# A change to a kernel

A Trainium2 kernel in raw Bass for eight cores. Each change is traced through the code before it is run; then its result is given, and at the end why.

## The inputs

From the reference program:

~~~python
D_MODEL = 1024
BATCH = 1
SEQ = 1024
DEPTH = 1
CHUNK = 64
N_META = 16
N_HEADS = 8
HEAD_DIM = 64
V_HEAD_DIM = 2 * HEAD_DIM
QK_COLS = N_HEADS * 2 * HEAD_DIM
ATTN_WIDTH = N_HEADS * V_HEAD_DIM
ROPE_DIMS = HEAD_DIM // 4
ROPE_THETA = 500000.0
Q_BLOCK = 128
NEG_INF = -1e30
CONV_WIDTH = D_MODEL
CONV_K = 31
SPLIT_IDX = [QK_COLS, 2 * QK_COLS, 2 * QK_COLS + ATTN_WIDTH,
             2 * QK_COLS + ATTN_WIDTH + 2 * CONV_WIDTH]
IN_COLS = 2 * QK_COLS + ATTN_WIDTH + 2 * CONV_WIDTH + 2 * D_MODEL
PEER_HEADS = 8
PEER_KEYS = 128
PEER_N = PEER_KEYS * PEER_KEYS
PEER_DKEY = 256
PEER_TOPK = 16
PEER_TOKEN_BLOCK = 128
LN_EPS = 1e-5
DEEPNORM_ALPHA = (2 * DEPTH) ** 0.25
DEEPNORM_BETA = (8 * DEPTH) ** -0.25
kernel_name = "hybrid_diffattn_conformer_peer_block"
~~~

The reference program's inputs, by name, type and shape, before any split over the cores:

~~~text
x: float32 [1, 1024, 1024]
meta: float32 [16, 1024]
ln_in_g: float32 [1024]
ln_in_b: float32 [1024]
w_in: float32 [1, 1024, 7168]
b_in: float32 [1, 7168]
lambda_q1: float32 [1, 64]
lambda_k1: float32 [1, 64]
lambda_q2: float32 [1, 64]
lambda_k2: float32 [1, 64]
subln_g: float32 [1, 128]
w_attn_proj: float32 [1, 1024, 1024]
dw_kernel: float32 [1, 31, 1024]
dw_bias: float32 [1, 1024]
conv_ln_g: float32 [1, 1024]
conv_ln_b: float32 [1, 1024]
w_conv_proj: float32 [1, 1024, 1024]
b_conv_proj: float32 [1, 1024]
w_out: float32 [1, 1024, 1024]
b_out: float32 [1, 1024]
ln1_g: float32 [1, 1024]
ln1_b: float32 [1, 1024]
peer_wq: float32 [1, 1024, 2048]
peer_subkeys: float32 [1, 8, 2, 128, 128]
peer_u: float32 [1, 16384, 1024]
peer_v: float32 [1, 16384, 1024]
ln2_g: float32 [1, 1024]
ln2_b: float32 [1, 1024]
~~~

## The kernel

This version passes the check below. Parts that the changes do not touch are left out, as marked.

~~~python
import math
import concourse.bass as bass
from concourse import mybir
F32 = mybir.dt.float32
F32R = mybir.dt.float32r
U32 = mybir.dt.uint32
ACT = mybir.ActivationFunctionType
ALU = mybir.AluOpType
AX = mybir.AxisListType
CORES = 8
P = 128
D = 1024
KD = D // P
T = 1024
M = 16
L = T + M
CHUNK = 64
HEADS = 8
HD = 64
ROT = HD // 8
TAPS = 31
PAD = TAPS - 1
# ... lines 23 to 25 left out
TILES = T // P + 1
BANK = 512
# ... lines 28 to 34 left out
META = PAD + T
# ... lines 36 to 62 left out
class Ring:
    def __init__(self):
        self.raw, self.hi, self.lo, self.landed, self.made = [], [], [], [], []
        self.raw_before, self.parts_before = [], []
        last, loads = dict(LENT), {}
        for i in range(CHUNKS):
# ... lines 69 to 71 left out
            self.raw.append(r), self.hi.append(h), self.lo.append(r)
# ... lines 73 to 80 left out
class Chain:
    def __init__(self, eng, sem):
        self.eng, self.sem, self.n = eng, sem, 0
    def mark(self, ins):
        ins.then_inc(self.sem, 1)
        self.n += 1
        return self.n
    def then(self, ins):
        self.eng.wait_ge(self.sem, self.mark(ins))
def row(ap, n=P):
    return ap.rearrange("(o d) -> o d", o=1).to_broadcast([n, ap.shape[0]])
def tile_cols(t):
    if t == TILES - 1:
        return META, M
    return OWN + t * P, P
def encoder_block(nc, A, out):
    def sem(name):
        return nc.alloc_semaphore(name=name)
    base = 16512
    def place(name, shape, at, dt=F32):
        return nc.alloc_sbuf_tensor_at(name, shape, dt, offset=base + at)
    KB = 1024
# ... lines 103 to 105 left out
    HT = COLS * KD * 4
    KT = X + 2 * HT
    VA = KT + HALF * L * 4
    hT = place("hT", [P, 2, KD, COLS], X, F32R)
    hT_hi, hT_lo = hT[:, 0, :, :], hT[:, 1, :, :]
    kT = place("kT", [P, HALF, L], KT)
    v_sb = place("v_sb", [P, TILES, BANK], VA)
    W = VA + TILES * BANK * 4
    h_own = place("h_own", [P, D], W)
    UP = W + 4 * KB
    u_pad = place("u_pad", [P, KD, PAD + P], UP)
    YC = UP + KD * (PAD + P) * 4
    y_conv = place("y_conv", [P, KD, P], YC)
    MK = YC + 4 * KB
    kmask = place("kmask", [P, L], MK, F32R)
    PR = MK + L * 4
    prob = place("prob", [P, 2, L], PR)
    slot_at = [512 + 4 * KB * j for j in range(16)] + [TAIL + 4 * KB, TAIL + 8 * KB, VA, VA + 4 * KB, VA + 14 * KB, PR + 4 * KB]
# ... lines 124 to 126 left out
    WT = PR + 2 * L * 4
# ... lines 128 to 136 left out
    k_tok = place("k_tok", [P, 2, BANK], PR)
    rot = place("rot", [P, 4, 8, ROT], PR + 4 * KB)
    glu_t = place("glu_t", [P, 2, PAD + P], YC)
    glu_a = place("glu_a", [P, 2, PAD + P], YC + 1280)
    glu_parts = place("glu_parts", [P, 2, PAD + P], YC + 2560)
    prod = [place("prod0", [P, 4, P], PR + 5 * KB), place("prod1", [P, 4, P], QT + 4 * KB)]
# ... lines 143 to 146 left out
    tg = [beside(f"tg{g}", KD + g) for g in range(4)]
    cd = [beside(f"cd{f}", KD + 4 + f) for f in range(2)]
    v_bias = [beside(f"v_bias{f}", KD + 6 + f) for f in range(2)]
    zT_hi, zT_lo = (x[:, :, 704:704 + P] for x in (hT_hi, hT_lo))
# ... lines 151 to 154 left out
    z = place("z", [P, KD, P], YC)
    o_sq = place("o_sq", [P, 2, HALF, P], YC)
# ... lines 157 to 167 left out
    h1T_hi = place("h1T_hi", [P, KD, P], TAIL + 4 * KB, F32R)
    h1T_lo = place("h1T_lo", [P, KD, P], TAIL + 8 * KB, F32R)
# ... lines 170 to 174 left out
    h1T = place("h1T", [P, KD, P], X + 44 * KB)
# ... lines 176 to 196 left out
    def small(name, shape, dt=F32):
        nonlocal at
        n = 4
        for x in shape[1:]:
            n *= x
        h = place(name, shape, at, dt)
        at += (n + 31) // 32 * 32
        return h
    cos_t = small("cos_t", [P, TILES, ROT])
    sin_t = small("sin_t", [P, TILES, ROT])
# ... lines 207 to 215 stand in the diff
    sub_g = small("sub_g", [P, 2])
    stats = small("stats", [P, 2, 6])
    mv = small("mv", [P, 2, 2])
    std = small("std", [P, 2, 2])
    negmax = small("negmax", [P, 2])
    sums = small("sums", [P, 2, 2])
    rr = small("rr", [P, 2, 2])
    o_ms = small("o_ms", [P, 5, HEADS])
    iota = small("iota", [P, KEYS])
    eps = small("eps", [P, 1])
    ln_sum = small("ln_sum", [P, 2, 3])
    PS = nc.alloc_psum_tensor("ps", [P, 8, BANK], F32)
    raw_in = [sem(f"raw_in{j}") for j in range(SLOTS)]
    hi_made, lo_made, used = sem("hi_made"), sem("lo_made"), sem("used")
    first_in, rope_in, mask_in, param_in = sem("first_in"), sem("rope_in"), sem("mask_in"), sem("param_in")
    qkb_in, vb_in = sem("qkb_in"), sem("vb_in")
    x_first = [sem("x_first0"), sem("x_first1")]
    x_in = [sem("x_in0"), sem("x_in1")]
    x_used, ln_var, ln_std, ln_xn = sem("x_used"), sem("ln_var"), sem("ln_std"), sem("ln_xn")
    ln_tr, ln_hi, ln_lo = sem("ln_tr"), sem("ln_hi"), sem("ln_lo")
    chain, act_chain, eps_set = sem("chain"), sem("act_chain"), sem("eps_set")
# ... lines 237 to 243 stand in the diff
    y_tr, y_ev, y_var, y_std, y_hat = (sem("y_" + x) for x in ("tr", "ev", "var", "std", "hat"))
    z_tr, z_s, z_hi, z_lo = (sem("z_" + x) for x in ("tr", "s", "hi", "lo"))
    tgb_in, cdb_in, ga_ev, ga_th = (sem(x) for x in ("tgb_in", "cdb_in", "ga_ev", "ga_th"))
    o_small, o_var, o_std, o_norm = (sem("o_" + x) for x in ("small", "var", "std", "norm"))
    o_biased = sem("o_biased")
    o_tr, o_hi, o_lo = (sem("o_" + x) for x in ("tr", "hi", "lo"))
    m_done, m_tr, m_hi, m_lo, m_late = (sem("m_" + x) for x in ("done", "tr", "hi", "lo", "late"))
    o_late = sem("o_late")
    ln1_in, r_var, r_std, h1_done = (sem(x) for x in ("ln1_in", "r_var", "r_std", "h1_done"))
    h_tr, h_hi, h_lo, h_all = (sem("h_" + x) for x in ("tr", "hi", "lo", "all"))
    sub_in = sem("sub_in")
    qy_ev, qy_tr, qy_tev, qy_s, qy_sev = (sem("qy_" + x) for x in ("ev", "tr", "tev", "s", "sev"))
    cv_found, cv_exp, picked, p_tr, p_ev = (sem(x) for x in ("cv_found", "cv_exp", "picked", "p_tr", "p_ev"))
    ge, g_mm, g_ev = (sem(x) for x in ("ge", "g_mm", "g_ev"))
    hot_dve, hot_act, hot_bare = (sem(x) for x in ("hot_dve", "hot_act", "hot_bare"))
    vt, cf_done, ch, cl = sem("vt"), sem("cf_done"), sem("ch"), sem("cl")
    ln2_in, f_first, f_var, f_std = (sem(x) for x in ("ln2_in", "f_first", "f_var", "f_std"))
    f_done, f_out = sem("f_done"), sem("f_out")
# ... lines 262 to 271 left out
    def hi(i):
        return part_slot[ring.hi[i]][:, :]
    def lo(i):
        return part_slot[ring.lo[i]][:, :]
# ... lines 276 to 281 left out
    W_AT = [(5, j * P) for j in range(4)] + [(6, P + j * P) for j in range(3)] + [(5, 0), (5, P)]
    W_RUNS = [(0, 4), (4, 3), (7, 2)]
    AHEAD = (2, 2)
    FILL = 7
    def fill_bank(g):
        return FILL if g < len(FILL_GROUPS) - 1 else 4
    def half_tiles(bank, f, n=P):
        return PS[:, bank, :].rearrange("p (k c) -> p k c", k=4)[:, :, 0:n]
    LN_ROWS = [P] * 8 + [PAD + M]
    def ln_cols(j):
# ... lines 292 to 297 stand in the diff
        return b % 3 != 2
    def batch_count(b):
        return len([x for x in range(b + 1) if scaled_by_act(x) == scaled_by_act(b)])
    def fused(x):
        return x % 8 in (3, 6)
    def taps_until(u):
        return 4 * u if u <= TILES else 4 * TILES + 5 * (u - TILES)
    def qkv_first(half):
        return C_QKV2 if half else C_QKV
    def qkv_done(eng, half, u):
        first = qkv_first(half)
        if u == 0:
            eng.wait_ge(used, first + 4)
        elif u == TILES:
            eng.wait_ge(used, first + 8)
        elif u == 2 * TILES:
# ... lines 314 to 319 stand in the diff
        @block.sync
        def _(sp):
            sp.dma_start(xin[:, 0, :], A["x"][0]).then_inc(x_first[0], 16)
            for dst, src in ((ln_g[:, :], row(A["ln_in_g"])), (ln_b[:, :], row(A["ln_in_b"])),
                             (identity[:, :], A["identity"])):
                sp.dma_start(dst, src).then_inc(first_in, 16)
            in_values = min(i for i in range(CHUNKS) if ring.raw[i] >= 18)
# ... lines 327 to 337 left out
            for f in range(2):
                w = slice(f * BANK, f * BANK + BANK)
# ... lines 340 to 343 left out
        def _(pool):
            for dst, src in ((cos_t[:, :, :], A["rope_cos"]), (sin_t[:, :, :], A["rope_sin"])):
                pool.dma_start(dst, src).then_inc(rope_in, 16)
            for j in range(2, TILES):
# ... lines 348 to 350 left out
                else:
                    pool.dma_start(xin[0:PAD + M, j % 2, :], A["halo_meta"]).then_inc(x_in[j % 2], 16)
                if j == 2:
                    pool.dma_start(qk_bias[:, :], row(A["qk_bias"][0])).then_inc(qkb_in, 16)
            for dst, src in ((mask_raw[:, :], A["kmask"]), (qsel_raw[:, :], A["qsel"])):
                pool.dma_start(dst, src).then_inc(mask_in, 16)
            for dst, src in ((chan[:, :, :], A["chan"]), (taps[:, :, :], A["taps"]), (hmask[:, :], A["hmask"]),
# ... lines 358 to 360 left out
                pool.dma_start(dst, src).then_inc(param_in, 16)
# ... lines 362 to 364 left out
            def bias_rows(dst, name, halves, count):
                for g, half_row in zip(halves, dst):
                    pool.dma_start(half_row[:, :], row(A[name][g * BANK:g * BANK + BANK])).then_inc(count, 16)
            bias_rows(tg, "gate_bias", range(4), tgb_in)
            for dst, name, count in ((cd, "b_conv_proj", cdb_in), (v_bias, "v_bias", vb_in), (out_bias, "b_out", ln1_in),
                                     (ln1_g, "ln1_g", ln1_in), (ln1_b, "ln1_b", ln1_in)):
                bias_rows(dst, name, range(2), count)
# ... lines 372 to 374 left out
        def _(pe):
            def three(dst, w_hi, w_lo, x_hi, x_lo, first, last):
                nc.tensor.matmul(dst, w_hi, x_hi, start=first, stop=False)
                nc.tensor.matmul(dst, w_hi, x_lo, start=False, stop=False)
                return nc.tensor.matmul(dst, w_lo, x_hi, start=False, stop=last)
            def project(dst, x_hi, x_lo, first_chunk, quarters=range(4), halves=None):
                for q in quarters:
# ... lines 382 to 385 left out
                    for e in range(2):
                        k = 2 * q + e
                        w = slice(e * BANK, e * BANK + BANK)
                        ins = three(dst, x_hi[:, k, :], x_lo[:, k, :], hi(c)[:, w], lo(c)[:, w], k == 0, k == KD - 1)
                    ins.then_inc(used, 1)
            def whole(dst, xs, c, first, last):
                pe.wait_ge(raw_in[ring.raw[c]], ring.landed[c])
                for e in range(2):
                    ins = nc.tensor.matmul(dst, xs[e], raw(c)[:, e * BANK:e * BANK + BANK], start=first and e == 0,
                                           stop=last and e == 1)
                ins.then_inc(used, 1)
            def turn_half(src, f, banks, done, count):
                pe.wait_ge(done, f + 1)
                for k in range(4):
                    ins = nc.tensor.transpose(PS[:, banks[f], k * P:k * P + P],
                                              src[:, (4 * f + k) * P:(4 * f + k + 1) * P], identity[:, :])
                ins.then_inc(count, 1)
            def turn(src, banks, count):
                for f in range(2):
                    for k in range(4):
                        ins = nc.tensor.transpose(PS[:, banks[f], k * P:k * P + P],
                                                  src[:, (4 * f + k) * P:(4 * f + k + 1) * P], identity[:, :])
                    ins.then_inc(count, 1)
            def turn_ln(j):
                n = LN_ROWS[j]
                src = h_own[:, :] if j == 0 else xn[:, j % 2, :]
# ... lines 412 to 414 left out
                for f in range(2):
                    for k in range(4):
                        ins = nc.tensor.transpose(PS[:, ln_bank(f), k * P:k * P + n],
                                                  src[0:n, (4 * f + k) * P:(4 * f + k + 1) * P], identity[0:n, 0:n])
                    ins.then_inc(ln_tr, 1)
            pe.wait_ge(first_in, 48)
            def glu_piece(x):
# ... lines 422 to 426 left out
                both = PS[:, FILL, 0:2 * n].rearrange("p (s t) -> p s t", s=2)
                for k in range(KD):
                    w = slice(k * P, k * P + P)
                    if k == KD - 1:
                        nc.tensor.matmul(PS[:, FILL, 0:n], lo(c)[:, w], hT_hi[:, k, 0:n], start=False, stop=False)
                    ins = nc.tensor.matmul(both, hi(c)[:, w], hT[:, :, k, 0:n], start=k == 0, stop=k == KD - 1)
                    if k < KD - 1:
                        nc.tensor.matmul(PS[:, FILL, 0:n], lo(c)[:, w], hT_hi[:, k, 0:n], start=False, stop=False)
                ins.then_inc(used, 1)
            own_hi, own_lo = (x[:, :, OWN:OWN + P] for x in (hT_hi, hT_lo))
            def branch_piece(x):
                g, q = divmod(x, 4)
                conv = FILL_GROUPS[g][0] == "conv"
                if g == len(FILL_GROUPS) - 1:
                    pe.wait_ge(at_ex, 4 * HALF)
                elif g and q == 0:
                    pe.wait_ge(ga_ev, g)
                if conv and q == 0:
# ... lines 445 to 457 stand in the diff
                for q in range(4):
                    c = first + q
                    pe.wait_ge(lo_made, ring.made[c])
# ... lines 461 to 466 stand in the diff
                        ins.then_inc(used, 1)
                if not one:
                    ins.then_inc(pj, 1)
            def turn_qk(half, u):
                _, n = tile_cols(unit_tile(u))
                pe.wait_ge(qk_rope, half * 10 + u + 1)
                if u >= 2:
                    pe.wait_ge(tk_ev, half * 10 + u - 1)
# ... lines 475 to 477 left out
                ins.then_inc(tk, 1)
            def scores(half, h):
                g = half * HALF + h
                def run(m, i, at, last):
                    r = slice(m * HD, m * HD + HD)
# ... lines 483 to 500 left out
            def turn_weights(half, h, runs):
# ... lines 502 to 506 left out
                for b in runs:
# ... lines 508 to 510 left out
                    for j in range(j0, j0 + count):
                        n = P if j < TILES - 1 else M
                        bank, at = W_AT[j]
                        ins = nc.tensor.transpose(PS[0:n, bank, at:at + P], prob[:, 1, j * P:j * P + n],
                                                  identity[:, :])
                    ins.then_inc(at_tr, 1)
            def sum_values(half, h):
                g = half * HALF + h
                for j in range(TILES):
                    if j == 0:
                        pe.wait_ge(at_wt, 3 * g + 2)
                    elif j == W_RUNS[2][0]:
                        pe.wait_ge(at_wt, 3 * g + 3)
                    n = P if j < TILES - 1 else M
                    ins = nc.tensor.matmul(PS[:, 6, 0:P], wT[0:n, j, :], v_sb[0:n, j, h * P:h * P + P],
# ... lines 526 to 528 left out
            for half in range(2):
# ... lines 530 to 534 left out
                for u in range(2 * TILES + 1):
                    if half == 0 and 1 <= u <= TILES:
                        if u < TILES:
                            turn_ln(u)
                        pe.wait_ge(ln_lo, 2 * u)
                    qkv_unit(half, u)
                    if half == 1 and u == 2 * TILES - 1:
                        pe.wait_ge(conv_done, 2 * (TAPS - 1))
                        pe.wait_ge(at_oev, HALF)
                        pe.wait_ge(glu_copied, 2 * KD)
# ... lines 545 to 556 stand in the diff
                    turn(y_tok, (5, 6), z_tr)
                fill = branch_piece if half else glu_piece
                ahead = AHEAD[half]
                for x in range(ahead):
                    fill(x)
                for h in range(HALF):
                    if h + 1 < HALF:
# ... lines 564 to 584 left out
            def early(dst, x_hi, x_lo, first_chunk, first, last):
                for e in range(2):
                    c = first_chunk + e
                    pe.wait_ge(lo_made, ring.made[c])
                    for y in range(2):
                        k, w = 2 * e + y, slice(y * BANK, y * BANK + BANK)
                        ins = three(dst, x_hi[:, k, :], x_lo[:, k, :], hi(c)[:, w], lo(c)[:, w], first and k == 0,
                                    last and k == 3)
                    ins.then_inc(used, 1)
            def late(dst, x, first_chunk, first, last):
                for e in range(2):
                    whole(dst, [x[:, 2 * e + y, :] for y in range(2)], first_chunk + e, first and e == 0, last and e == 1)
# ... lines 597 to 657 left out
            for i in range(C_V - C_U):
# ... lines 659 to 668 left out
                elif i == 1:
                    score_query(3)
                elif i == PICKS:
# ... lines 672 to 676 left out
                elif i >= COEFS and i - COEFS in (0, 2):
# ... lines 678 to 680 left out
            def second(i, f):
# ... lines 682 to 684 left out
                w = slice(f * BANK, f * BANK + BANK)
                return three(PS[:, 4 + f, :], c_hi[:, b % 2, j, :], c_lo[:, b % 2, j, :], hi(c)[:, w], lo(c)[:, w],
# ... lines 687 to 700 left out
        def _(act):
            made = 0
            def high(upto):
                nonlocal made
                for i in range(made, min(upto, CHUNKS)):
                    if i in WHOLE:
                        continue
# ... lines 708 to 710 left out
                    nc.scalar.activation(hi(i), raw(i), ACT.Copy).then_inc(hi_made, 1)
                made = max(made, min(upto, CHUNKS))
            c = Chain(act, act_chain)
            def ln_moments(j):
# ... lines 715 to 719 left out
                nc.scalar.activation(mv[0:n, u, 0:1], total, ACT.Copy, scale=1.0 / D)
                c.then(nc.scalar.activation(shift, total, ACT.Copy, scale=-1.0 / D))
                c.then(nc.scalar.activation(xn[0:n, u, :], xin[0:n, u, :], ACT.Square, bias=shift, accum_out=square))
                nc.scalar.activation(std[0:n, u, 1:2], square, ACT.Sqrt, bias=eps[0:n, :],
                                     scale=1.0 / D).then_inc(ln_std, 1)
            def root(j):
                act.wait_ge(ln_var, j + 1)
                n, u = LN_ROWS[j], j % 2
                nc.scalar.activation(std[0:n, u, 1:2], std[0:n, u, 0:1], ACT.Sqrt).then_inc(ln_std, 1)
            def high_ln(j):
# ... lines 730 to 737 stand in the diff
                    act.wait_ge(turned, f + 1)
                    nc.scalar.activation(dst[:, 4 * f:4 * f + 4, :], half_tiles(banks[f], f), ACT.Copy,
                                         scale=scale).then_inc(count, 1)
            def glu_out(j):
                act.wait_ge(glu_sum, 2 * j + 1)
                nc.scalar.activation(glu_t[:, j % 2, :], glu_t[:, j % 2, :], ACT.Tanh,
                                     scale=0.5).then_inc(glu_ev, 1)
            taken = 0
            def tap_products(upto):
                nonlocal taken
                for x in range(taken, min(upto, 2 * TAPS)):
                    if fused(x):
                        continue
# ... lines 751 to 753 left out
                    for y in range(4):
                        j = 4 * q + y
                        src = u_pad[:, j, k:k + P]
                        if k == 0:
                            ins = nc.scalar.activation(y_conv[:, j, :], src, ACT.Identity, bias=chan[:, 2, j:j + 1],
                                                       scale=taps[:, j, 0:1])
                        else:
                            ins = nc.scalar.activation(prod[q][:, y, :], src, ACT.Copy, scale=taps[:, j, k:k + 1])
# ... lines 762 to 771 left out
            def qk_copy(half, u):
                c0, n = tile_cols(unit_tile(u))
                act.wait_ge(tk, half * 10 + u + 1)
                src = half_tiles(4 + u % 2, 0, n)
                if u == 0:
                    nc.scalar.activation(qT[:, :, :], src, ACT.Copy, scale=HD ** -0.5).then_inc(tk_ev, 1)
                else:
                    nc.scalar.activation(kT[:, :, c0 - OWN:c0 - OWN + n], src, ACT.Copy).then_inc(tk_ev, 1)
            def v_copy(half, u):
# ... lines 781 to 787 stand in the diff
                    act.wait_ge(at_mx, 2 * g + 2)
                    act.wait_ge(at_mix, g)
                    if g >= 2:
                        act.wait_ge(at_rr, g - 1)
                else:
                    act.wait_ge(at_tr, 3 * g)
                nc.scalar.activation(prob[:, m, :], S[m], ACT.Exp, bias=negmax[:, m:m + 1],
                                     accum_out=sums[:, g % 2, m:m + 1]).then_inc(at_ex, 1)
            def weights_copy(g, runs):
                for b in runs:
                    j0, count = W_RUNS[b]
                    act.wait_ge(at_tr, 3 * g + b + 1)
                    bank, at = W_AT[j0]
                    full = count if b < 2 else count - 1
                    ins = nc.scalar.activation(wT[:, j0:j0 + full, :].rearrange("p j t -> p (j t)"),
                                               PS[:, bank, at:at + full * P], ACT.Copy)
                    if b == 2:
                        bank, at = W_AT[TILES - 1]
                        ins = nc.scalar.activation(wT[0:M, TILES - 1, :], PS[0:M, bank, at:at + P], ACT.Copy)
# ... lines 807 to 816 left out
            for half in range(2):
# ... lines 818 to 822 left out
                for u in range(2 * TILES + 1):
# ... lines 824 to 835 left out
                    if half == 1 and u == 2 * TILES:
                        for f in range(2):
                            act.wait_ge(y_tr, f + 1)
                            nc.scalar.activation(y_tok[:, f * BANK:f * BANK + BANK], PS[:, 6 + f, :],
                                                 ACT.Copy).then_inc(y_ev, 1)
# ... lines 841 to 844 left out
                    elif u == TILES + 2:
                        act.wait_ge(mask_in, 32)
                        nc.scalar.activation(kmask[:, :], mask_raw[:, :], ACT.Copy).then_inc(mask_made, 1)
                        nc.scalar.activation(qsel[:, :], qsel_raw[:, :], ACT.Copy).then_inc(mask_made, 1)
# ... lines 849 to 858 left out
                if half:
                    for f in range(2):
                        act.wait_ge(z_tr, f + 1)
                        for k in range(4 * f, 4 * f + 4):
                            ins = nc.scalar.activation(z[:, k, :], PS[:, 5 + f, (k % 4) * P:(k % 4 + 1) * P], ACT.Silu,
                                                       bias=chan[:, 4, k:k + 1], scale=chan[:, 3, k:k + 1])
                        ins.then_inc(z_s, 1)
                for h in range(HALF):
# ... lines 867 to 880 left out
                    elif h == 0:
                        act.wait_ge(used, C_FILL)
                        for f in range(2):
                            act.wait_ge(z_s, f + 1)
                            nc.scalar.activation(zT_hi[:, 4 * f:4 * f + 4, :], z[:, 4 * f:4 * f + 4, :],
                                                 ACT.Copy).then_inc(z_hi, 1)
                    elif h == 1:
# ... lines 888 to 891 left out
                    nc.scalar.activation(o_all[:, g, :], PS[:, 6, 0:P], ACT.Copy, scale=rr[:, g % 2, 0:1]).then_inc(at_oev, 1)
# ... lines 893 to 901 left out
            nc.scalar.activation(oT_late[:, :, :], half_tiles(7, 1), ACT.Copy, scale=sub_g[:, 1:2]).then_inc(o_late, 1)
# ... lines 903 to 908 left out
            nc.scalar.activation(mT_late[:, :, :], half_tiles(3, 1), ACT.Copy, scale=0.5).then_inc(m_late, 1)
# ... lines 910 to 913 left out
            def query_copy(g):
# ... lines 915 to 917 left out
                nc.scalar.activation(q_tok[:, g % 2, :], PS[:, g % 2, :], ACT.Copy).then_inc(qy_ev, 1)
            def turned_copy(g):
# ... lines 920 to 922 left out
                nc.scalar.activation(qyT[:, g % 2, :, :], half_tiles(2 + g % 2, 0), ACT.Copy).then_inc(qy_tev, 1)
            def score_copy(g):
                act.wait_ge(qy_s, g + 1)
                nc.scalar.activation(s[:, 4 * g:4 * g + 4, :], half_tiles(4 + g % 2, 0), ACT.Copy).then_inc(qy_sev, 1)
            for g in range(4):
                high(C_QUERY + 4 * g + 8)
                if g == 0:
                    act.wait_ge(h_lo, 2)
                    nc.scalar.activation(h1T[:, :, :], PS[:, 6:8, :].rearrange("p f (k t) -> p (f k) t", t=P),
                                         ACT.Copy).then_inc(h_all, 1)
# ... lines 933 to 937 left out
            def scale_hots(b):
                act.wait_ge(hot_bare, batch_count(b))
                for x in range(BATCH):
                    y = BATCH * b + x
                    ins = nc.scalar.activation(hot2[:, b % 2, x, :], hot2[:, b % 2, x, :], ACT.Copy,
                                               scale=picks[:, 2, y:y + 1])
                ins.then_inc(hot_act, 1)
            def gate_copy(b):
                act.wait_ge(g_mm, b + 1)
                t = BATCH * b
                nc.scalar.activation(gate_tab[:, :, t:t + BATCH], PS[:, b % 2, :].rearrange("p (t a) -> p a t", t=BATCH),
                                     ACT.Copy).then_inc(g_ev, 1)
            def high_coef(b):
# ... lines 951 to 953 left out
                nc.scalar.activation(c_hi[:, b % 2, :, :], gate_tab[:, 4 * b:4 * b + 4, :], ACT.Copy).then_inc(ch, 1)
            for i in range(C_V - C_U):
# ... lines 956 to 964 left out
                elif i == 1:
                    score_copy(3)
                elif i == SEARCH + 24:
                    act.wait_ge(cv_found, 1)
                    nc.scalar.activation(pick[:, 2, :, :], pick[:, 2, :, :], ACT.Exp).then_inc(cv_exp, 1)
                elif i == PICKS:
                    act.wait_ge(p_tr, 1)
                    nc.scalar.activation(picks[:, :, :].rearrange("p j t -> p (j t)"), PS[:, 2, 0:3 * P],
                                         ACT.Copy).then_inc(p_ev, 1)
                elif i in (COEFS + 2, COEFS + 5):
# ... lines 975 to 986 left out
        def _(dve):
            c = Chain(dve, chain)
            made = 0
            def low(upto):
                nonlocal made
                for i in range(made, min(upto, CHUNKS)):
                    if i in WHOLE:
                        continue
                    dve.wait_ge(hi_made, ring.made[i])
                    nc.vector.tensor_tensor(lo(i), raw(i), hi(i).bitcast(F32),
                                            ALU.subtract).then_inc(lo_made, 1)
# ... lines 998 to 1002 left out
            def variance(n, u, count):
                c.then(nc.vector.bn_aggr(mv[0:n, u, :], stats[0:n, :, :].rearrange("p a b -> p (a b)")))
                nc.vector.tensor_scalar(std[0:n, u, 0:1], mv[0:n, u, 1:2], LN_EPS, None, ALU.add).then_inc(count, 1)
            def norm(j):
                n, u = LN_ROWS[j], j % 2
                dst = h_own[:, :] if j == 0 else xn[0:n, u, :]
# ... lines 1009 to 1015 left out
                nc.vector.scalar_tensor_tensor(dst, xin[0:n, u, :], mv[0:n, u, 0:1], ln_g[0:n, :], ALU.subtract,
                                               ALU.mult).then_inc(x_used, 1)
                dve.wait_ge(ln_std, j + 1)
                c.then(nc.vector.reciprocal(std[0:n, u, 1:2], std[0:n, u, 1:2]))
                dve.wait_ge(x_used, j + 1)
                nc.vector.scalar_tensor_tensor(dst, dst, std[0:n, u, 1:2], ln_b[0:n, :], ALU.mult,
                                               ALU.add).then_inc(ln_xn, 1)
            def low_ln(j):
# ... lines 1024 to 1032 stand in the diff
                    k = slice(4 * f, 4 * f + 4)
                    dve.wait_ge(high_made, f + 1)
                    nc.vector.scalar_tensor_tensor(dst[:, k, :], half_tiles(banks[f], f), scale,
                                                   high_part[:, k, :].bitcast(F32), ALU.mult,
                                                   ALU.subtract).then_inc(count, 1)
            def glu_add(x):
                j, value = divmod(x, 2)
# ... lines 1040 to 1042 left out
                dst = (glu_a if value else glu_t)[:, j % 2, :]
# ... lines 1044 to 1048 left out
                nc.vector.scalar_tensor_tensor(dst, glu_parts[:, 0, :], chan[:, 1 - value, j:j + 1],
                                               glu_parts[:, 1, :], ALU.add, ALU.add).then_inc(glu_sum, 1)
            def glu_mix(j):
                dve.wait_ge(glu_ev, j + 1)
                dve.wait_ge(glu_sum, 2 * j + 2)
                nc.vector.scalar_tensor_tensor(u_pad[:, j, :], glu_t[:, j % 2, :], 1.0, glu_a[:, j % 2, :], ALU.add,
                                               ALU.mult).then_inc(u_done, 1)
            taken = 2
            def add_taps(upto):
                nonlocal taken
                for x in range(taken, min(upto, 2 * TAPS)):
# ... lines 1060 to 1062 left out
                    if fused(x):
                        for j in range(4 * q, 4 * q + 4):
                            ins = nc.vector.scalar_tensor_tensor(y_conv[:, j, :], u_pad[:, j, k:k + P],
                                                                 taps[:, j, k:k + 1], y_conv[:, j, :], ALU.mult,
                                                                 ALU.add)
                    else:
                        dve.wait_ge(tap_done, len([z for z in range(x + 1) if not fused(z)]))
                        y = y_conv[:, 4 * q:4 * q + 4, :]
                        ins = nc.vector.tensor_tensor(y, y, prod[q][:, :, :], ALU.add)
# ... lines 1072 to 1077 stand in the diff
            low(2)
            norm(1)
            low(4)
            def qk_out(half, u):
                t = unit_tile(u)
                _, n = tile_cols(t)
                done = half * 10 + u
                qkv_done(dve, half, u)
                if u >= 2:
# ... lines 1087 to 1093 stand in the diff
                r1, r2 = xm[:, :, 0:ROT], xm[:, :, ROT:2 * ROT]
                cs, sn = (y[0:n, t, :].unsqueeze(1).to_broadcast([n, 8, ROT]) for y in (cos_t, sin_t))
                for j, (a, b) in enumerate(((r1, cs), (r2, sn), (r2, cs), (r1, sn))):
                    ins = nc.vector.tensor_tensor(rot[0:n, j, :, :], a, b, ALU.mult)
                c.then(ins)
                nc.vector.tensor_tensor(r1, rot[0:n, 0, :, :], rot[0:n, 1, :, :], ALU.subtract)
                nc.vector.tensor_tensor(r2, rot[0:n, 2, :, :], rot[0:n, 3, :, :], ALU.add).then_inc(qk_rope, 1)
# ... lines 1101 to 1105 left out
            def mix(half, h):
# ... lines 1107 to 1114 left out
                nc.vector.scalar_tensor_tensor(prob[:, 1, :], prob[:, 1, :], rr[:, g % 2, 1:2], prob[:, 0, :],
                                               ALU.mult, ALU.add).then_inc(at_mix, 1)
            def branch_add(x):
                kind, g = FILL_GROUPS[x]
                dst = tg[g] if kind == "gate" else cd[g]
# ... lines 1120 to 1122 left out
                nc.vector.tensor_tensor(dst[:, :], PS[:, fill_bank(x), :], dst[:, :], ALU.add).then_inc(ga_ev, 1)
            def mean_squares(f):
                hs = slice(f * HALF, f * HALF + HALF)
# ... lines 1126 to 1128 left out
                nc.vector.scalar_tensor_tensor(o2, v_bias[f][:, :], lam[:, 4:5], o2, ALU.mult,
                                               ALU.add).then_inc(o_biased, 1)
# ... lines 1131 to 1133 left out
                nc.vector.tensor_reduce(o_ms[:, 0, hs], o_sq[:, 0, :, :], AX.X, ALU.add)
                dve.wait_ge(o_small, f + 1)
                c.then(nc.vector.tensor_reduce(o_ms[:, 3, hs], o_sq[:, 1, :, :], AX.X, ALU.add))
            for half in range(2):
                first = qkv_first(half)
                fill = C_FILL if half else C_GLU
                if half == 1:
                    dve.wait_ge(u_done, KD)
                    nc.vector.tensor_tensor(u_pad[:, :, 0:PAD], u_pad[:, :, 0:PAD],
                                            hmask[:, :].unsqueeze(1).to_broadcast([P, KD, PAD]),
# ... lines 1144 to 1149 left out
                for u in range(2 * TILES + 1):
# ... lines 1151 to 1164 left out
                    if half == 1 and u == 2 * TILES:
# ... lines 1166 to 1169 left out
                        nc.vector.tensor_scalar(y_tok[:, :], y_tok[:, :], mv[:, 0, 0:1], std[:, 0, 1:2], ALU.subtract,
                                                ALU.mult).then_inc(y_hat, 1)
                if half == 0:
                    dve.wait_ge(param_in, 9 * 16)
                    c.then(nc.vector.tensor_tensor(lamp[:, :, :], lamv[:, 0:4:2, :], lamv[:, 1:4:2, :], ALU.mult))
                    nc.vector.tensor_reduce(lam[:, 0:2], lamp[:, :, :], AX.X, ALU.add).then_inc(lam_sum, 1)
                    nc.vector.tensor_scalar(taps[:, :, :], taps[:, :, :], 0.5, None, ALU.mult).then_inc(halved, 1)
                    nc.vector.tensor_scalar(sub_g[:, 1:2], sub_g[:, 0:1], 1.0 - LAM_INIT, None, ALU.mult)
                    dve.wait_ge(lam_exp, 1)
                    c.then(nc.vector.tensor_tensor(lam[:, 2:3], lam[:, 0:1], lam[:, 1:2], ALU.subtract))
# ... lines 1180 to 1185 stand in the diff
                low(fill + 3)
                if half == 0:
                    glu_add(1)
                low(fill + 4)
                mix(half, 0)
                for h in range(HALF):
                    low(fill + 4 * h + AHEAD[half] + 4)
# ... lines 1193 to 1202 left out
                    if half == 1 and h == 0:
                        for f in range(2):
                            k = slice(4 * f, 4 * f + 4)
                            dve.wait_ge(z_hi, f + 1)
                            nc.vector.tensor_tensor(zT_lo[:, k, :], z[:, k, :], zT_hi[:, k, :].bitcast(F32),
                                                    ALU.subtract).then_inc(z_lo, 1)
                    if half == 1 and h == 1:
                        mean_squares(0)
                    if half == 1 and h == 2:
                        dve.wait_ge(ln1_in, 96)
                        for f in range(2):
                            w = slice(f * BANK, f * BANK + BANK)
                            nc.vector.scalar_tensor_tensor(h_own[:, w], h_own[:, w], ALPHA, out_bias[f][:, :], ALU.mult,
                                                           ALU.add).then_inc(halved, 1)
# ... lines 1217 to 1228 left out
            nc.vector.tensor_scalar(o_ms[:, 0, :], o_ms[:, 0, :], 1.0 / P, LN_EPS, ALU.mult, ALU.add)
            c.then(nc.vector.tensor_scalar(o_ms[:, 4, :], o_ms[:, 2, :], -1.0, 1.0, ALU.mult, ALU.add))
            nc.vector.scalar_tensor_tensor(o_ms[:, 1, :], o_ms[:, 3, :], 1.0 / P, o_ms[:, 2, :], ALU.mult, ALU.mult)
            c.then(nc.vector.tensor_tensor(o_ms[:, 0, :], o_ms[:, 0, :], o_ms[:, 4, :], ALU.mult))
            nc.vector.tensor_tensor(o_ms[:, 1, :], o_ms[:, 1, :], o_ms[:, 0, :], ALU.add).then_inc(o_var, 1)
            c.then(nc.vector.scalar_tensor_tensor(o_ms[:, 4, :], o_ms[:, 2, :], 2.0 ** -70, o_ms[:, 4, :], ALU.mult,
                                                  ALU.add))
# ... lines 1236 to 1241 left out
            for f in range(2):
                hs = slice(f * HALF, f * HALF + HALF)
# ... lines 1244 to 1252 left out
            for f in range(2):
                ins = nc.vector.scalar_tensor_tensor(cd[f][:, :], tg[2 + f][:, :], 1.0, cd[f][:, :], ALU.add, ALU.mult)
            c.then(ins)
            for f in range(2):
                w = slice(f * BANK, f * BANK + BANK)
                low(C_OUT + 2 if f else C_ATTN + 8)
                dve.wait_ge(used, C_ATTN + 4 * f + 4)
                c.then(nc.vector.scalar_tensor_tensor(merged[:, w], tg[f][:, :], 1.0, PS[:, f, :], ALU.add, ALU.mult))
                nc.vector.tensor_tensor(merged[:, w], merged[:, w], cd[f][:, :], ALU.add).then_inc(m_done, 1)
# ... lines 1262 to 1267 left out
            for f in range(2):
                w = slice(f * BANK, f * BANK + BANK)
                low(C_QUERY + f + 1)
                dve.wait_ge(used, C_OUT + 2 * f + 6)
                c.then(nc.vector.tensor_tensor(res[:, w], PS[:, 4 + f, :], h_own[:, w], ALU.add))
# ... lines 1273 to 1275 left out
            for f in range(2):
                w = slice(f * BANK, f * BANK + BANK)
                c.then(nc.vector.scalar_tensor_tensor(res[:, w], res[:, w], mv[:, 0, 0:1], ln1_g[f][:, :], ALU.subtract,
# ... lines 1279 to 1282 left out
                nc.vector.scalar_tensor_tensor(h1[:, w], res[:, w], std[:, 0, 1:2], ln1_b[f][:, :], ALU.mult,
                                               ALU.add).then_inc(h1_done, 1)
            low_turned(h1T_lo, h1T_hi, (6, 7), h_hi, h_lo, 1.0)
            low(C_QUERY + 20)
            def best_eight(vals, src, rows):
                for x in rows:
                    ins = nc.vector.max(vals[:, x, 0:8], src[:, x, :])
                c.then(ins)
            def index_and_drop(vals, idx, src, left, rows):
                for x in rows:
                    nc.vector.max_index(idx[:, x, 0:8], vals[:, x, 0:8], src[:, x, :])
                    ins = nc.vector.match_replace(left[:, x, :], vals[:, x, 0:8], src[:, x, :], LOWEST)
# ... lines 1295 to 1304 left out
            def search(x):
                if x < 2:
                    best_eight(sv, s, range(8 * x, 8 * x + 8))
                elif x < 6:
                    index_and_drop(sv, si, s, s_left, range(4 * (x - 2), 4 * (x - 2) + 4))
                elif x < 8:
                    next_eight(sv, s_left, range(8 * (x - 6), 8 * (x - 6) + 8))
                elif x < 10:
                    index_next(sv, si, s_left, range(8 * (x - 8), 8 * (x - 8) + 8))
                elif x == 10:
                    c.then(nc.vector.tensor_copy(sf[:, :, :], si[:, :, :]))
                    c.then(nc.vector.tensor_tensor(cand[:, :, :].rearrange("p h (a b) -> p h a b", a=K),
                                                   sv[:, 0:HEADS, :].unsqueeze(3).to_broadcast([P, HEADS, K, K]),
                                                   sv[:, HEADS:2 * HEADS, :].unsqueeze(2)
                                                   .to_broadcast([P, HEADS, K, K]), ALU.add))
                elif x < 13:
                    best_eight(cv, cand, range(4 * (x - 11), 4 * (x - 11) + 4))
                elif x < 17:
                    index_and_drop(cv, ci, cand, cand_left, range(2 * (x - 13), 2 * (x - 13) + 2))
                elif x < 19:
                    next_eight(cv, cand_left, range(4 * (x - 17), 4 * (x - 17) + 4))
                elif x < 21:
                    index_next(cv, ci, cand_left, range(4 * (x - 19), 4 * (x - 19) + 4))
                elif x == 21:
                    nc.vector.tensor_tensor(pick[:, 2, :, :], cv[:, :, :], cv[:, :, 0:1].to_broadcast([P, HEADS, K]),
                                            ALU.subtract).then_inc(cv_found, 1)
# ... lines 1331 to 1333 left out
                elif x < 28:
# ... lines 1335 to 1340 left out
                    elif y == 1:
                        c.then(nc.vector.tensor_tensor(e4, e4, sf[:, j * HEADS:j * HEADS + HEADS, :].unsqueeze(2)
                                                       .to_broadcast([P, HEADS, K, K]), ALU.mult))
                    else:
                        c.then(nc.vector.tensor_reduce(pick[:, j, :, :].rearrange("p h k -> p (h k)"), eq[:, :, :],
                                                       AX.X, ALU.add))
                elif x == 28:
                    dve.wait_ge(cv_exp, 1)
                    c.then(nc.vector.tensor_reduce(gs[:, 0, :], pick[:, 2, :, :], AX.X, ALU.add))
# ... lines 1350 to 1353 left out
            def hots(b):
                if b >= 2:
                    dve.wait_ge(g_mm, b - 1)
                t = slice(BATCH * b, BATCH * b + BATCH)
# ... lines 1358 to 1369 left out
            def coef(b):
                dve.wait_ge(vt, b + 1)
                g4 = gate_tab[:, 4 * b:4 * b + 4, :]
                nc.vector.tensor_tensor(g4, half_tiles(2 + b % 2, 0), g4, ALU.mult).then_inc(cf_done, 1)
            def low_coef(b):
                dve.wait_ge(ch, b + 1)
                nc.vector.tensor_tensor(c_lo[:, b % 2, :, :], gate_tab[:, 4 * b:4 * b + 4, :],
                                        c_hi[:, b % 2, :, :].bitcast(F32), ALU.subtract).then_inc(cl, 1)
            for i in range(C_V - C_U):
# ... lines 1379 to 1390 left out
                elif i == COEFS + 4:
                    coef(1)
                elif i in (COEFS + 3, COEFS + 6):
# ... lines 1394 to 1402 left out
            for f in range(2):
                if f == 1:
                    dve.wait_ge(used, CHUNKS)
                w = slice(f * BANK, f * BANK + BANK)
                c.then(nc.vector.scalar_tensor_tensor(final[:, w], h1[:, w], ALPHA, PS[:, 4 + f, :], ALU.mult, ALU.add))
# ... lines 1408 to 1411 left out
            for f in range(2):
                w = slice(f * BANK, f * BANK + BANK)
                c.then(nc.vector.scalar_tensor_tensor(final[:, w], final[:, w], mv[:, 0, 0:1], ln2_g[:, w],
                                                      ALU.subtract, ALU.mult))
# ... lines 1416 to 1418 left out
                nc.vector.scalar_tensor_tensor(final[:, w], final[:, w], std[:, 0, 1:2], ln2_b[:, w], ALU.mult,
                                               ALU.add).then_inc(f_done, 1)
def _layout(inputs):
# ... lines 1422 to 1428 left out
    def stationary(w):
        n = w.shape[1] // P
        return w.reshape(KD, P, n, P).transpose(2, 1, 0, 3).reshape(n, P, KD * P)
# ... lines 1432 to 1437 left out
    for half in range(2):
# ... lines 1439 to 1446 left out
    qsel[0::HD], qsel[1::HD, 0:CHUNK] = 1.0, 1.0
    common = {
# ... lines 1449 to 1452 left out
        "taps": f("dw_kernel").reshape(TAPS, KD, P).transpose(2, 1, 0),
# ... lines 1454 to 1472 left out
    for core in range(CORES):
        order = [core] + [x for x in range(CORES) if x != core]
        flat = frames.reshape(T, D)
        before = flat[core * P - PAD:core * P] if core else np.concatenate([meta[:PAD - M], meta])
        where = np.concatenate([M + x * P + np.arange(P) for x in order]
                               + [np.arange(M), np.zeros(P - M, np.int64)])
        kmask = np.zeros((P, L), np.float32)
        for slot, x in enumerate(order):
            if x > core:
                kmask[0::HD, slot * P:slot * P + P] = MASKED
        kmask[1::HD, CHUNK:P] = MASKED
# ... lines 1484 to 1486 left out
        if core == 0:
            hmask[:, 0:PAD - M] = 0.0
# ... lines 1489 to 1504 left out
~~~

## The check

Each version is built for the chip and then run in the instruction-level simulator with its race detector on. The run must end, and the outputs must be finite and agree with the reference within bounds. A version can fail by a data race, a semaphore race, a deadlock, NaN or inf, wrong values, a read of memory that it has not written, or a refusal by the build. The simulator fills memory that was never written with NaN and refuses most reads of bytes that still belong to an earlier tile. The race detector takes semaphore waits and drains, with what follows from them, as order. Queue order serves between TensorE's matmuls and transposes, except in the row-tile case below; on another engine it does not order a compute instruction's write after an earlier compute instruction's read, whatever the distance. It also counts as data races, when nothing orders them, two engines on one PSUM bank and 32-partition quadrant, reads included; two matmuls from different row tiles of one tiling mode into one bank and quadrant; and two Pool instructions in which different Q7 cores both read or both write the same 16 partitions, the cores being counted from each operand's start partition. A wait on an engine's compute instruction covers its earlier compute instructions. Most reads of SBUF or PSUM bytes last written under another tensor's name are refused, padding included.

## Change 1, to the kernel above

~~~diff
--- before.py
+++ after.py
@@ -207,9 +207,10 @@
     taps = small("taps", [P, KD, TAPS])
     hmask = small("hmask", [P, PAD])
     lamv = small("lamv", [P, 4, HD])
-    lamp = small("lamp", [P, 2, HD])
     qsel = small("qsel", [P, P], F32R)
-    qsel_raw = small("qsel_raw", [P, P])
+    metaT = small("metaT", [P, KD, 3 * M], F32R)
+    lamp = place("lamp", [P, 2, HD], PR + 4 * KB)
+    qsel_raw = place("qsel_raw", [P, P], YC + 3200)
     at = TAIL + 13 * KB + 512
     chan = small("chan", [P, 5, KD])
     lam = small("lam", [P, 6])
@@ -237,7 +238,7 @@
     halved, mask_made, lam_sum, lam_exp = sem("halved"), sem("mask_made"), sem("lam_sum"), sem("lam_exp")
     glu_copied, glu_sum, glu_ev, u_done, u_masked = sem("glu_copied"), sem("glu_sum"), sem("glu_ev"), sem("u_done"), sem("u_masked")
     tap_done, conv_done = sem("tap_done"), sem("conv_done")
-    pj, qk_ev, qk_rope, tk, tk_ev, v_ev = (sem(x) for x in ("pj", "qk_ev", "qk_rope", "tk", "tk_ev", "v_ev"))
+    pj, qk_ev, qk_rope, tk, tk_ev, v_ev, v_meta = (sem(x) for x in ("pj", "qk_ev", "qk_rope", "tk", "tk_ev", "v_ev", "v_meta"))
     at_s, at_mx, at_ex, at_rr, at_mix = (sem("at_" + x) for x in ("s", "mx", "ex", "rr", "mix"))
     at_rest = sem("at_rest")
     at_tr, at_wt, at_o, at_oev = (sem("at_" + x) for x in ("tr", "wt", "o", "oev"))
@@ -292,6 +293,8 @@
         if j < TILES - 1:
             return [(0, P, OWN + j * P)]
         return [(0, PAD, 0), (PAD, M, META)]
+    def meta_part(j, c0):
+        return j == TILES - 1 and c0 == META
     def ln_bank(f):
         return 6 + f
     def scaled_by_act(b):
@@ -314,6 +317,8 @@
             eng.wait_ge(used, first + 12)
         else:
             eng.wait_ge(pj, half * 16 + (u if u < TILES else u - 1))
+    def unit_bank(u):
+        return 5 if u == 2 * TILES else u % 4
     def unit_tile(u):
         return 0 if u == 0 else (u - 1) % TILES
     with nc.Block() as block:
@@ -445,13 +450,23 @@
                     pe.wait_ge(z_lo, 2)
                 project(PS[:, fill_bank(g), :], zT_hi if conv else own_hi, zT_lo if conv else own_lo, C_FILL + 4 * g,
                         [q])
+            def stacked(bank, k, w_hi, w_lo):
+                both, high_rows = metaT[:, k, :], metaT[:, k, 0:M]
+                if k == KD - 1:
+                    nc.tensor.matmul(PS[0:M, bank, :], high_rows, w_lo, start=False, stop=False)
+                ins = nc.tensor.matmul(PS[0:3 * M, bank, :], both, w_hi, start=k == 0, stop=k == KD - 1)
+                if k < KD - 1:
+                    ins = nc.tensor.matmul(PS[0:M, bank, :], high_rows, w_lo, start=False, stop=False)
+                return ins
             def qkv_unit(half, u):
                 t = unit_tile(u)
                 c0, n = tile_cols(t)
-                bank = u % 4
+                bank = unit_bank(u)
                 first = qkv_first(half) + (0 if u == 0 else 4 if u <= TILES else 8)
                 one = u in (0, TILES, 2 * TILES)
-                if u >= 4 + 10:
+                if u == 2 * TILES:
+                    pe.wait_ge(tk_ev, (half + 1) * 10)
+                elif u >= 4 + 10:
                     pe.wait_ge(v_ev, half * TILES + u - 13)
                 elif u >= 4:
                     pe.wait_ge(qk_ev, half * 10 + u - 3)
@@ -461,6 +476,9 @@
                     for e in range(2):
                         k = 2 * q + e
                         w = slice(e * BANK, e * BANK + BANK)
+                        if t == TILES - 1:
+                            ins = stacked(bank, k, hi(c)[:, w], lo(c)[:, w])
+                            continue
                         ins = three(PS[0:n, bank, :], hT_hi[:, k, c0:c0 + n], hT_lo[:, k, c0:c0 + n],
                                     hi(c)[:, w], lo(c)[:, w], k == 0, k == KD - 1)
                     if one:
@@ -545,12 +563,12 @@
                         turn(y_conv[:, :, :].rearrange("p k t -> p (k t)"), (6, 7), y_tr)
                     if 1 <= u <= 10:
                         turn_qk(half, u - 1)
-                pe.wait_ge(v_ev, (half + 1) * TILES)
-                pe.wait_ge(tk_ev, (half + 1) * 10)
+                pe.wait_ge(v_ev, (half + 1) * TILES - 1)
                 if half == 0:
                     pe.wait_ge(ln_lo, 2 * TILES)
                     pe.wait_ge(mask_made, 2)
                 scores(half, 0)
+                pe.wait_ge(v_ev, (half + 1) * TILES)
                 if half == 1:
                     pe.wait_ge(y_ev, 2)
                     pe.wait_ge(y_hat, 1)
@@ -730,8 +748,8 @@
                 for f in range(2):
                     act.wait_ge(ln_tr, 2 * j + f + 1)
                     for r0, n, c0 in ln_cols(j):
-                        ins = nc.scalar.activation(hT_hi[:, 4 * f:4 * f + 4, c0:c0 + n],
-                                                   half_tiles(ln_bank(f), f)[:, :, r0:r0 + n], ACT.Copy)
+                        dst = metaT[:, 4 * f:4 * f + 4, 0:M] if meta_part(j, c0) else hT_hi[:, 4 * f:4 * f + 4, c0:c0 + n]
+                        ins = nc.scalar.activation(dst, half_tiles(ln_bank(f), f)[:, :, r0:r0 + n], ACT.Copy)
                     ins.then_inc(ln_hi, 1)
             def high_turned(dst, banks, turned, count, scale=1.0, halves=range(2)):
                 for f in halves:
@@ -781,7 +799,8 @@
                 t = unit_tile(u)
                 _, n = tile_cols(t)
                 qkv_done(act, half, u)
-                nc.scalar.activation(v_sb[0:n, t, :], PS[0:n, u % 4, :], ACT.Copy).then_inc(v_ev, 1)
+                nc.scalar.activation(v_sb[0:n, t, :], PS[0:n, unit_bank(u), :],
+                                     ACT.Copy).then_inc(v_meta if t == TILES - 1 else v_ev, 1)
             def exp_map(half, h, m):
                 g = half * HALF + h
                 if m == 0:
@@ -1024,9 +1043,12 @@
                 for f in range(2):
                     dve.wait_ge(ln_hi, 2 * j + f + 1)
                     for r0, n, c0 in ln_cols(j):
-                        ins = nc.vector.tensor_tensor(hT_lo[:, 4 * f:4 * f + 4, c0:c0 + n],
-                                                      half_tiles(ln_bank(f), f)[:, :, r0:r0 + n],
-                                                      hT_hi[:, 4 * f:4 * f + 4, c0:c0 + n].bitcast(F32), ALU.subtract)
+                        ks = slice(4 * f, 4 * f + 4)
+                        src, dst = hT_hi[:, ks, c0:c0 + n], hT_lo[:, ks, c0:c0 + n]
+                        if meta_part(j, c0):
+                            src, dst = metaT[:, ks, 0:M], metaT[:, ks, 2 * M:3 * M]
+                        ins = nc.vector.tensor_tensor(dst, half_tiles(ln_bank(f), f)[:, :, r0:r0 + n],
+                                                      src.bitcast(F32), ALU.subtract)
                     ins.then_inc(ln_lo, 1)
             def low_turned(dst, high_part, banks, high_made, count, scale, halves=range(2)):
                 for f in halves:
@@ -1072,6 +1094,7 @@
                     ins.then_inc(conv_done, 1)
                 taken = max(taken, min(upto, 2 * TAPS))
             nc.vector.memset(eps[:, :], LN_EPS).then_inc(eps_set, 1)
+            nc.vector.memset(metaT[:, :, M:2 * M], 0.0)
             norm(0)
             low(1)
             low_ln(0)
@@ -1087,7 +1110,11 @@
                     dve.wait_ge(tk, done - 1)
                 bias = qk_bias[0:n, (0 if u == 0 else BANK):(BANK if u == 0 else D)]
                 x = k_tok[0:n, u % 2, :]
-                nc.vector.tensor_tensor(x, PS[0:n, u % 4, :], bias, ALU.add).then_inc(qk_ev, 1)
+                if t == TILES - 1:
+                    c.then(nc.vector.tensor_tensor(x, PS[0:n, u % 4, :], bias, ALU.add))
+                    nc.vector.tensor_tensor(x, PS[2 * M:3 * M, u % 4, :], x, ALU.add).then_inc(qk_ev, 1)
+                else:
+                    nc.vector.tensor_tensor(x, PS[0:n, u % 4, :], bias, ALU.add).then_inc(qk_ev, 1)
                 dve.wait_ge(qk_ev, done + 1)
                 dve.wait_ge(qk_rope, done)
                 xm = x.rearrange("p (x d) -> p x d", d=HD)
@@ -1180,6 +1207,9 @@
                     c.then(nc.vector.tensor_scalar(lam[:, 3:4], lam[:, 2:3], LAM_INIT, None, ALU.add))
                     nc.vector.tensor_scalar(lam[:, 5:6], lam[:, 3:4], -1.0, None, ALU.mult)
                     c.then(nc.vector.tensor_scalar(lam[:, 4:5], lam[:, 3:4], -1.0, 1.0, ALU.mult, ALU.add))
+                dve.wait_ge(v_meta, half + 1)
+                v_rest = v_sb[0:M, TILES - 1, :]
+                nc.vector.tensor_tensor(v_rest, PS[2 * M:3 * M, unit_bank(2 * TILES), :], v_rest, ALU.add).then_inc(v_ev, 1)
                 maxima(half, 0)
                 if half == 0:
                     glu_add(0)
~~~

### Trace

1. The hunks in order.
 - Allocation: `lamp` and `qsel_raw` leave the small area for `PR + 4 * KB` and `YC + 3200`. `metaT` [P, 8, 48] F32R joins the small area.
 - Semaphore `v_meta` is new.
 - `meta_part(j, c0)` is true for j = 8, c0 = META.
 - `unit_bank(u)` is 5 for u = 18, else u % 4.
 - `stacked` is new; `qkv_unit` uses it for t = 8 (u = 9 and 18). Unit 18 waits on `tk_ev`.
 - Before `scores(half, 0)` PE waits `v_ev` one lower; the full count is waited for after it.
 - ACT `high_ln` writes the meta columns to `metaT[.., 0:16]`.
 - ACT `v_copy` reads `unit_bank(u)`; the meta tile counts on `v_meta`.
 - DVE `low_ln` writes the meta low part to `metaT[.., 32:48]`.
 - DVE memsets `metaT[.., 16:32]`.
 - DVE `qk_out` adds PSUM rows 32:48 for the meta tile.
 - DVE finishes `v_sb[0:16, 8, :]` and increments `v_ev`.

2. Space. `lamp` took 2·64·4 = 512 B, `qsel_raw` 512 B, and `metaT` takes 8·48·4 = 1536 B, so the first small area grows by 512 B. Its start is left out and the total cannot be formed. The later `at = TAIL + 13 * KB + 512` restarts the count, so the following names do not shift.

3. `stacked` arithmetic. Stationary columns are hi (0:16), zeros (16:32), lo (32:48). The product with `w_hi` puts hi·w_hi in rows 0:16, zero in 16:32, lo·w_hi in 32:48. `high_rows` with `w_lo` adds hi·w_lo in rows 0:16. Rows 0:16 plus rows 32:48 are the three products of `three`. Does the start flag harm a partial sum? At k = 0 the 48-row matmul has `start` and goes first; it clears the bits of quadrants 0 and 1 of that bank, as the Trainium skill's PSUM page states. Every later write has `start=False`. At k = 7 the 16-row matmul goes first and the 48-row one closes with `stop`. The returned `ins` is the last issued in each k, so `used` is incremented on the last matmul of the chunk. Closed.

4. Who writes `metaT` before PE reads it? Zeros: the DVE memset near the kernel's start. Hi: ACT with j = 8, counted on `ln_hi`. Lo: DVE, counted on `ln_lo` after waiting `ln_hi`. Unit 9 is preceded by `pe.wait_ge(ln_lo, 2 * u)` = 18, which is j = 8's second half; a wait on that DVE instruction covers the earlier memset. All 48 columns are written under that name. The memset output is F32R on VectorE with value 0; the Trainium skill does not say that this dtype is refused, though no other printed memset writes F32R. That leaves a small build risk.

5. Is anyone still reading the meta columns of `hT`? `glu_piece` reads columns from 0, `own_hi` OWN:OWN+P, and `zT` lies at 704:832. Both meta units go through `stacked`. No printed reader of the unwritten columns remains.

6. `qk_out` at u = 9. Bank 9 % 4 = 1. `c.then` completes x = PS[0:16] + bias, then `PS[2 * M:3 * M, ...]` is added with `.then_inc(qk_ev, 1)`. One input is PSUM, one SBUF, so the two-PSUM rule and the two-SBUF quadrant hazard do not apply; start partition 32 is a quadrant start. Bank 1's next writer is unit 13, which waits `qk_ev` half·10 + 10, the second add. Closed.

7. Unit 18 in bank 5. Earlier use: `turn_qk` writes banks 4 + u % 2, last bank 5 for u = 9. ACT's tenth copy brings `tk_ev` to (half+1)·10, which unit 18 waits for. `turn_qk(half, 9)` was issued by PE at u = 10, so PE does not wait for its own later work. In half 1 the y transposes use banks 6 and 7. LayerNorm uses 6 and 7.

8. Who next touches bank 5? `turn_weights` (W_AT banks 5 and 6) and `turn(y_tok, (5, 6), z_tr)`, both after the new `pe.wait_ge(v_ev, (half + 1) * TILES)`. Does `scores` write bank 5? Its lines are partly left out. Two maps of 1040 columns are 2080 fp32, four banks and 32 columns, and the last fill group takes bank 4 only after `at_ex` reaches 4·HALF. That fits banks 0 to 4. DVE reads rows 32:48 only after `v_meta`, so ACT's read is over. Closed as far as printed.

9. `v_ev` has two incrementers. Half 0: ACT gives 8 (u = 10 to 17), DVE the ninth after `v_meta`, which ACT increments after its eight. Units 14 to 17 wait 1 to 4, the pre-score wait is 8. Half 1: ACT's next increment follows PE work issued after PE waited for 9; its waits are 10 to 13, 17, 18. No wait can be met by a different increment. Closed.

10. Deadlock? DVE waits `v_meta` half+1, needing ACT's copy of unit 18, which needs PE's unit 18 and not `scores`. `scores(half, 0)` runs without DVE's ninth count; DVE then adds, and PE passes. `y_hat` and `y_ev` come from u = 18, before the new DVE wait. No cycle appears.

11. `qsel_raw` at YC + 3200 to 3712 lies inside `glu_parts[:, 1, :]` (YC + 3192 to 3824). Pool's DMA fills it, and ACT reads it after `mask_in` 32, incrementing `mask_made`. GLU matmuls are issued after `pe.wait_ge(mask_made, 2)`, so any copy into `glu_parts` follows the read. An earlier tenant of YC in the left-out lines cannot be judged.

12. `lamp` at PR + 4096, 512 B, covers `rot[:, 0:2]`. DVE queue order does not order the `lamp` write after the `r1` subtract of unit 9 that reads those bytes. Does some wait stand between? No printed `qk_rope` wait on DVE between the two covers unit 9. Units 10 to 18 follow, in which DVE's `low` calls wait `hi_made`. ACT work issued after its `act.wait_ge(tk, ...)` for unit 9 follows PE's wait for `qk_rope` 10, so a chunk made high after that copy supplies the order. Those call lines are left out; the point stays open.

13. After `lamp`: `prob` overlaps it (map 0 ends at PR + 4160). ACT's first exp needs `negmax` from `maxima`, later on DVE than the `lamp` reduce, so the `at_mx` wait covers it. The chunk slot at PR + 4 KB is also in the list; the slots from 18 on include `v_sb`'s bytes, and their lending schedule is left out.

14. Weighing. No printed line shows a certain fault. The riskiest new accesses are the `lamp` write over `rot` (a possible race, probably ordered through `hi_made`) and the DVE read of bank 5, closed by `pe.wait_ge(v_ev, (half + 1) * TILES)`. The F32R memset is a smaller build risk. The forecast is a pass, with a data race as the next candidate.

Verdict before the run: it passes the check (chance of passing: 62 in 100).

### Result

The version was refused by the build.

~~~text
AssertionError: memset: ap has dtype dt.float32r, which MEMSET cannot write (the compiler back end fails NEFF generation with NCC_IXCG864, an ISA check); memset a float32 bitcast of the access pattern instead, ap.bitcast(dt.float32), which fills it with the constant's float32 bits (a float32r matmul truncates the low 12 mantissa bits of whatever the tile holds)
  line 1531, in kernel: encoder_block(nc, args, out)
  line 1005, in encoder_block: @block.vector
  line 1097, in _: nc.vector.memset(metaT[:, :, M:2 * M], 0.0)
~~~

## Trying a fix

Steps 4 and 14 of the trace already named this build risk. The message's line 1097 is `nc.vector.memset(metaT[:, :, M:2 * M], 0.0)`, and `metaT` is declared F32R, the dtype that MEMSET cannot write. The repair has to fill the same 16 zero columns through a float32 view of them.

~~~diff
--- before.py
+++ after.py
@@ -1095,5 +1095,5 @@
                 taken = max(taken, min(upto, 2 * TAPS))
             nc.vector.memset(eps[:, :], LN_EPS).then_inc(eps_set, 1)
-            nc.vector.memset(metaT[:, :, M:2 * M], 0.0)
+            nc.vector.memset(metaT[:, :, M:2 * M].bitcast(F32), 0.0)
             norm(0)
             low(1)
~~~

The bitcast hands the memset a float32 access pattern, so the refusal ends; it keeps the tensor name, the bytes and the order, and zero has the same bits in both dtypes. It is the only added memset on an F32R tile. No count or space total moves. What the refusal may have hidden stays: the `lamp` write over `rot`, the left-out lending of bytes at `PR + 4 * KB` and `YC + 3200`, and the bank 5 reads. A data race is the likeliest second fault. Chance of passing: 66 in 100.

The patched version passed the check.

The pass confirms that the float32 view ends the refusal, and it reports neither the `lamp` race nor the bank 5 fault that the forecast feared; the patched version was not run on a chip. The patch cures the fault for the check. It gives up no overlap and no part of the change, and no other printed memset names an F32R tile.

## Why change 1 failed

The deciding rule comes from the builder's message: the dtype of the access pattern handed to a memset counts, whatever the value written, and float32r is refused while the program is being built. Order and counts play no part.

Before the change the one printed memset was `nc.vector.memset(eps[:, :], LN_EPS)`, and `eps` takes the default dtype of `small`, F32. A fill of 0.0 through the bitcast is all zero bits, so the stacked matmul reads exact zeros.

On a chip. The build refuses this version, so no program exists and nothing reaches a chip.

The trace in hindsight. Step 4 saw the decisive pair, an F32R output on a memset, and noted that "no other printed memset writes F32R", yet left only "a small build risk". The printed code gives the dtype in full: F32R in the `small` call and no bitcast on the memset. The F32R outputs printed elsewhere come from ACT activations and from DVE `tensor_tensor` or `scalar_tensor_tensor`, so they vouch for nothing about a memset.

Step 14 ranked this below a possible race of `lamp` over `rot`. Its "No printed line shows a certain fault" and its forecast of a pass were wrong, since the refused line is printed in the diff. The patched version keeps the placement of `lamp` and passed, so the point that step 12 left open brought no race report.

Step 6's claim that one input is PSUM and one SBUF holds.

To carry over. When a change adds a memset over a tile declared float32r, check the dtype of the access pattern itself: the builder refuses float32r there, and a float32 bitcast with the value 0.0 writes the same zero bits.
